# A change to a kernel

A Trainium2 kernel in Tile. Each change is traced through the code before it is run; then its result is given, and at the end why.

## The inputs

From the reference program:

~~~python
D_MODEL = 2048
BATCH = 1
SEQ = 256
DEPTH = 1
PLE_DIM = 256
CONV_WIDTH = D_MODEL // 2
CONV_K = 3
HG_DK = 128
HG_DV = 128
HG_HEADS = (D_MODEL // 2) // HG_DV
CHUNK = 32
D_FF = ((8 * D_MODEL // 3 + 127) // 128) * 128
LN_EPS = 1e-5
RMS_EPS = 1e-6
ALPHA = (2.0 * DEPTH) ** 0.25
BETA = (8.0 * DEPTH) ** -0.25
MIX_SIZES = (CONV_WIDTH,) * 3 + (HG_HEADS * HG_DK,) * 2 + (HG_HEADS * HG_DV,) * 2 + (D_MODEL,) * 2
MIX_COLS = sum(MIX_SIZES)
kernel_name = "hybrid_conv_hgrn2_macaron_deepnorm"
_drawn_inputs = setup_inputs
def setup_inputs(seed: int = 0) -> dict:
    key = jax.random.key(seed)
    ks = jax.random.split(key, 18)
    nrm = lambda k, shape, scale: jax.random.normal(k, shape, jnp.float32) * scale
    L = DEPTH
    return {
        "x": nrm(ks[0], (BATCH, SEQ, D_MODEL), 1.0),
        "p": nrm(ks[1], (L, BATCH, SEQ, PLE_DIM), 1.0),
        "ln_g": 1.0 + nrm(ks[2], (L, 4, D_MODEL), 0.02),
        "ln_b": nrm(ks[3], (L, 4, D_MODEL), 0.02),
        "ffn1_w_in": nrm(ks[4], (L, D_MODEL, 2 * D_FF), D_MODEL ** -0.5),
        "ffn1_w_out": nrm(ks[5], (L, D_FF, D_MODEL), BETA * D_FF ** -0.5),
        "mix_w_in": nrm(ks[6], (L, D_MODEL, MIX_COLS), D_MODEL ** -0.5),
        "conv_w": nrm(ks[7], (L, CONV_K, CONV_WIDTH), CONV_K ** -0.5),
        "hg_lower_bound": nrm(ks[8], (L + 1, HG_HEADS * HG_DK), 0.1),
        "hg_norm_w": 1.0 + nrm(ks[9], (L, HG_DV), 0.02),
        "branch_w_conv": nrm(ks[10], (L, CONV_WIDTH, D_MODEL), BETA * CONV_WIDTH ** -0.5),
        "branch_w_hgrn": nrm(ks[11], (L, HG_HEADS * HG_DV, D_MODEL), BETA * (HG_HEADS * HG_DV) ** -0.5),
        "mix_w_out": nrm(ks[12], (L, D_MODEL, D_MODEL), BETA * D_MODEL ** -0.5),
        "ffn2_w_in": nrm(ks[13], (L, D_MODEL, 2 * D_FF), D_MODEL ** -0.5),
        "ffn2_w_out": nrm(ks[14], (L, D_FF, D_MODEL), BETA * D_FF ** -0.5),
        "ple_w_gate": nrm(ks[15], (L, D_MODEL, D_MODEL), D_MODEL ** -0.5),
        "ple_w_proj": nrm(ks[16], (L, PLE_DIM, D_MODEL), BETA * PLE_DIM ** -0.5),
    }
def setup_inputs(seed=0):
    import zlib
    import numpy as np
    out = dict(_drawn_inputs(seed))
    spreads = {}
    factors = {'hg_lower_bound': 8.0, 'hg_norm_w': 8.0}
    for name, (base, spread) in spreads.items():
        noise = np.random.default_rng([zlib.crc32(name.encode()), seed]).standard_normal(out[name].shape)
        drawn = base * np.exp(spread * noise) if base else spread * noise
        out[name] = __import__('jax').numpy.asarray(drawn.astype(out[name].dtype))
    for name, factor in factors.items():
        out[name] = (out[name] * factor).astype(out[name].dtype)
    return out
~~~

## The kernel

This version passes the check below. Parts that the changes do not touch are left out, as marked.

~~~python
from bisect import insort
from collections import deque
from contextlib import ExitStack, nullcontext
import concourse.bass as bass
import concourse.tile as tile
from concourse import mybir
from concourse._compat import with_exitstack
from concourse.masks import make_identity
F32 = mybir.dt.float32
F32R = mybir.dt.float32r
I32 = mybir.dt.int32
AF = mybir.ActivationFunctionType
ALU = mybir.AluOpType
PSUM = bass.MemoryType.PSUM
P = 128
D = 2048
S = 256
NT = 2
DFF = 5504
CW = 1024
CC = 512
KG = 2
NRAW = 4
NMAIN = 6
SPLIT = (8, 8)
# ... lines 26 to 32 stand in the diff
class Stat:
    def __init__(self):
        self.parts = {}
    def get(self, t, k):
        h, l = self.parts[t, k // 4]
        return h[:, k % 4, :], l[:, k % 4, :]
class Unit:
    def __init__(self, stat, w, row, nk, col, width, epi, split=SPLIT):
        self.stat, self.w, self.row, self.nk = stat, w, row, nk
        self.col, self.width, self.epi = col, width, epi
        self.blocks = []
        k = 0
        for n in split:
            end = min(nk, k + n)
# ... lines 47 to 52 stand in the diff
                 ffn2_w_in, ffn2_w_out, ple_w_gate, ple_w_proj, out):
    nc = tc.nc
    def pool(name, bufs=1, **kw):
        return ctx.enter_context(tc.tile_pool(name=name, bufs=bufs, **kw))
    low = pool("low", side="left")
    wp = pool("wp", side="left")
    op = pool("op", side="left")
    const = pool("const", side="right")
    res = pool("res", side="right")
# ... lines 62 to 78 stand in the diff
    gate = {}
    background = deque()
    def defer(delay, fn):
        insort(later, (state["tick"] + delay, fn), key=lambda e: e[0])
    def step_background():
        while background:
# ... lines 85 to 87 left out
            except StopIteration:
                background.popleft()
        return False
    def tick():
        state["tick"] += 1
        while later and later[0][0] <= state["tick"]:
            later.pop(0)[1]()
        step_background()
    def drain():
        while later or background:
            if later:
                later.pop(0)[1]()
            else:
                step_background()
    def need(stat, t, k):
        while (t, k // 4) not in stat.parts:
            if later:
                later.pop(0)[1]()
            elif not step_background():
                raise AssertionError("operand never made")
        return stat.get(t, k)
    def gated(part):
        ins, n = gate.get(part, (None, 0))
        gate[part] = (ins, n - 1)
        return tc.issue_after(ins) if n > 0 else nullcontext()
    def settle(c):
        while c in unsettled:
            later.pop(0)[1]()
# ... lines 116 to 119 left out
    xt = [res.tile([P, D], F32, tag=f"x{t}", name=f"x{t}") for t in range(NT)]
# ... lines 121 to 124 left out
    def load_x(t, c):
        nc.sync.dma_start(xt[t][:, c * CC : (c + 1) * CC], xin[t][:, c * CC : (c + 1) * CC])
    masks = {}
    for b in (1, 2, 4, 8, 16, 32, 64):
        n = 64 // b
        m = const.tile([P, n, b], F32, tag=f"mask{b}", name=f"mask{b}")
        nc.gpsimd.memset(m, 1.0)
        nc.gpsimd.affine_select(out=m, in_=m, compare_op=ALU.is_ge, fill=0.0, base=0,
                                pattern=[[-2 * b, n], [0, b]], channel_multiplier=1)
# ... lines 134 to 146 stand in the diff
        lf = l[:, :nb, :].rearrange("p a b -> p (a b)")
        nc.scalar.copy(hf, src)
        nc.vector.tensor_tensor(out=lf, in0=src, in1=hf.bitcast(F32), op=ALU.subtract)
        stat.parts[t, g] = (h, l)
    def to_stat(stat, t, g, src, nb, tag):
        tp = transposed(src, nb)
        halves(stat, t, g, tp[:, : nb * P], nb, tag)
    def turn_blocks(dst, src, nb):
        cols = src[:, : nb * P].rearrange("p (a b c) -> p a b c", b=4, c=32)
        for q in range(4):
            for b in range(4):
                nc.vector.transpose(dst[32 * b : 32 * b + 32, :nb, 32 * q : 32 * q + 32], cols[32 * q : 32 * q + 32, :, b, :])
    def to_stat_blocks(stat, t, g, src, nb, tag):
# ... lines 160 to 165 stand in the diff
            stats[t] = st.tile([P, 4, 6], F32, tag="bn", name="bn", bufs=2)
        nc.vector.bn_stats(stats[t][:, c, :], xt[t][:, c * CC : (c + 1) * CC])
    def rsqrt_of(v, n, mul, add):
        w = st.tile([P, n], F32, tag=f"w{n}", name="w", bufs=4)
        m = st.tile([P, n], F32, tag=f"n{n}", name="m", bufs=4)
        r = st.tile([P, n], F32, tag=f"r{n}", name="r", bufs=4)
        u = st.tile([P, n], F32, tag=f"u{n}", name="u", bufs=4)
        nc.vector.tensor_scalar(out=w, in0=v, scalar1=4.0 * mul, scalar2=4.0 * add, op0=ALU.mult, op1=ALU.add)
        nc.scalar.activation(r, w, AF.Sqrt)
        nc.vector.tensor_scalar(out=m, in0=v, scalar1=-4.0 * mul, scalar2=-4.0 * add, op0=ALU.mult, op1=ALU.add)
        nc.vector.reciprocal(r, r)
        if n == 1:
            nc.vector.scalar_tensor_tensor(out=u, in0=r, scalar=m, in1=r, op0=ALU.mult, op1=ALU.mult)
        else:
            nc.vector.tensor_tensor(out=u, in0=r, in1=r, op=ALU.mult)
            nc.vector.tensor_tensor(out=u, in0=u, in1=m, op=ALU.mult)
        nc.vector.scalar_tensor_tensor(out=r, in0=u, scalar=3.0, in1=r, op0=ALU.add, op1=ALU.mult)
        return r
    def moments(t, scale):
        mv = st.tile([P, 2], F32, tag="mv", name="mv", bufs=2)
        nc.vector.bn_aggr(mv, stats[t])
        return mv[:, 0:1], rsqrt_of(mv[:, 1:2], 1, 1.0, LN_EPS / scale ** 2)
    def affine_rows(i, c, ts):
        gb = rp.tile([P, KG, CC], F32, tag="raw", name="gb", bufs=NRAW)
        for a, src in enumerate((ln_g, ln_b)):
            nc.sync.dma_start(gb[:, a, :], src[0, i : i + 1, c * CC : (c + 1) * CC].broadcast_to([P, CC]))
        def apply():
            for t in ts:
                xc = xt[t][:, c * CC : (c + 1) * CC]
                nc.vector.tensor_tensor(out=xc, in0=xc, in1=gb[:, 0, :], op=ALU.mult)
                nc.vector.tensor_tensor(out=xc, in0=xc, in1=gb[:, 1, :], op=ALU.add)
            unsettled.remove(c)
        defer(4, apply)
# ... lines 199 to 206 stand in the diff
                k = i * 16 + 4 * c + a
# ... lines 208 to 217 stand in the diff
            for c in range(4):
                unsettled.add(c)
                defer(40 + 20 * c, lambda c=c: affine_rows(i, c, range(NT)))
    def layer_norm_out(t, gb):
        mean, r = moments(t, 1.0)
        for c in range(4):
            xc = xt[t][:, c * CC : (c + 1) * CC]
            nc.vector.scalar_tensor_tensor(out=xc, in0=xc, scalar=mean, in1=gb[c], op0=ALU.subtract, op1=ALU.mult)
            nc.vector.scalar_tensor_tensor(out=xc, in0=xc, scalar=r, in1=gb[4 + c], op0=ALU.mult, op1=ALU.add)
# ... lines 227 to 263 stand in the diff
    ffn(x0, w1i, w1o, 0, x1)
    wm = mix_w_in[0]
    lb = const.tile([P, 8], F32, name="lb")
    oml = const.tile([P, 8], F32, name="oml")
    cw = const.tile([P, 24], F32, name="cw")
    def small_loads():
        gb = st.tile([96, P], F32, tag="junk", name="gbr", bufs=1)
        nc.sync.dma_start(gb[0:48, :], ln_g[0, 0:3, :].rearrange("i (k c) -> (i k) c", c=P))
        nc.sync.dma_start(gb[48:96, :], ln_b[0, 0:3, :].rearrange("i (k c) -> (i k) c", c=P))
        nc.sync.dma_start(rows[0:16, :], hg_lower_bound.rearrange("r (h d) -> (r h) d", d=P))
        nc.sync.dma_start(rows[16:40, :], conv_w[0].rearrange("k (b c) -> (k b) c", c=P))
        nc.sync.dma_start(normw, hg_norm_w.broadcast_to([P, P]))
        pin = [st.tile([P, CC], F32, tag="h", name="pin", bufs=3) for t in range(NT)]
# ... lines 277 to 283 stand in the diff
                tp = transposed(pin[t], 2)
                ph = low.tile([P, 2, P], F32R, tag=f"ph{t}", name="ph")
                pl = low.tile([P, 2, P], F32R, tag=f"pl{t}", name="pl")
                hf = ph.rearrange("p a b -> p (a b)")
                nc.scalar.copy(hf, tp[:, :256])
                nc.vector.tensor_tensor(out=pl.rearrange("p a b -> p (a b)"), in0=tp[:, :256],
                                        in1=hf.bitcast(F32), op=ALU.subtract)
# ... lines 291 to 297 stand in the diff
        nc.vector.tensor_copy(both, tp[:, :16])
        nc.vector.tensor_copy(cw, tp[:, 16:40])
        nc.vector.tensor_tensor(out=top, in0=both[:, :8], in1=both[:, 8:], op=ALU.max)
        nc.vector.tensor_tensor(out=both[:, :8], in0=both[:, :8], in1=top, op=ALU.subtract)
        nc.vector.tensor_tensor(out=both[:, 8:], in0=both[:, 8:], in1=top, op=ALU.subtract)
        nc.scalar.activation(both, both, AF.Exp)
        nc.vector.tensor_tensor(out=top, in0=both[:, :8], in1=both[:, 8:], op=ALU.add)
        nc.vector.reciprocal(top, top)
        nc.vector.tensor_tensor(out=lb, in0=both[:, :8], in1=top, op=ALU.mult)
        nc.vector.tensor_tensor(out=oml, in0=both[:, 8:], in1=top, op=ALU.mult)
    def hgrn(j, ys, qT, fT, kT, v, sg):
        AT = rtile([P, 4, NT, P], F32, tag="AT", name="AT")
        suf = rtile([P, 4, S], F32, tag="suf", name="suf")
        kb = rtile([P, 4, S], F32, tag="kb", name="kb")
# ... lines 312 to 318 stand in the diff
        yield
        nc.vector.tensor_tensor(out=AT.rearrange("p h t c -> p (h t) c"),
                                in0=ident.unsqueeze(1).to_broadcast([P, 8, P]),
                                in1=dg[:, :8].unsqueeze(2).to_broadcast([P, 8, P]), op=ALU.mult)
        nc.gpsimd.tensor_copy(kb, kT)
        yield
        for b in (1, 2, 4, 8, 16, 32, 64):
# ... lines 326 to 333 left out
            qd = rtile([P, 4, NT, 64], F32, tag="qd", name="qd", bufs=2)
            nc.vector.tensor_tensor(out=qd.rearrange("p h t (n b) -> p (h t n) b", b=b), in0=q_r, in1=f_r, op=ALU.mult)
            if b > 1:
                kd_l, kd_r = lr(kb)
                nc.vector.tensor_tensor(out=kd_l, in0=k_l, in1=s_l, op=ALU.mult)
                kd = kb
# ... lines 340 to 346 stand in the diff
                                     qd[:, h, t, :], start=True, stop=True)
            tot_r = f_r[:, :, b - 1 : b].to_broadcast([P, 4 * n, b])
            tot_l = f_l[:, :, b - 1 : b].to_broadcast([P, 4 * n, b])
            nc.vector.tensor_tensor(out=s_l, in0=s_l, in1=tot_r, op=ALU.mult)
            yield
            nc.vector.tensor_tensor(out=f_r, in0=f_r, in1=tot_l, op=ALU.mult)
            yield
            a_r = AT.rearrange("p h t (n two b) -> p (h t) n two b", two=2, b=b)[:, :, :, 1, :]
            nc.vector.copy_predicated(
                a_r, masks[b].bitcast(I32).unsqueeze(1).to_broadcast([P, 8, 64 // b, b]),
                gp.rearrange("p (a n b) -> p a n b", a=8, b=b))
            yield
        qd = rtile([P, 4, P], F32, tag="qd", name="qd", bufs=2)
        nc.vector.tensor_tensor(out=qd, in0=qT[:, :, P:], in1=fT[:, :, P:], op=ALU.mult)
# ... lines 361 to 374 stand in the diff
                    nc.tensor.matmul(po[:, c], AT[:, h, 0, :], v[0][:, c], start=True, stop=True)
                else:
                    nc.tensor.matmul(po[:, c], A01[:, h, :], v[0][:, c], start=True, stop=False)
                    nc.tensor.matmul(po[:, c], AT[:, h, 1, :], v[1][:, c], start=False, stop=True)
            yield
            ss = st.tile([P, 4], F32, tag="ss", name="ss", bufs=2)
            junk = st.tile([P, P], F32, tag="junk", name="junk", bufs=1)
            for h in range(4):
                nc.scalar.activation(junk, po[:, h * P : (h + 1) * P], AF.Square, accum_out=ss[:, h : h + 1])
            r = rsqrt_of(ss, 4, 1.0 / P, RMS_EPS)
            yield
            y = st.tile([P, CC], F32, tag="h", name="y", bufs=3)
            for h in range(4):
                c = slice(h * P, (h + 1) * P)
                nc.vector.scalar_tensor_tensor(out=y[:, c], in0=po[:, c], scalar=r[:, h : h + 1], in1=sg[t][:, c],
                                               op0=ALU.mult, op1=ALU.mult)
            yield
            yield
            to_stat(ys, t, j, y, 4, "g")
            yield
    ya, yb = Stat(), Stat()
    def hgrn_units(j):
        hold = {}
        v, sg = {}, {}
        def epi_f(t, acc):
# ... lines 400 to 402 left out
            s = st.tile([P, CC], F32, tag="h", name="s", bufs=3)
            nc.scalar.activation(s, acc, AF.Sigmoid)
            def fn():
                cols = slice(t * P, (t + 1) * P)
                tp = transposed(s, 4)
                for h in range(4):
                    i = 4 * j + h
                    nc.vector.tensor_scalar(out=hold["f"][:, h, cols], in0=tp[:, h * P : (h + 1) * P],
                                            scalar1=oml[:, i : i + 1], scalar2=lb[:, i : i + 1],
                                            op0=ALU.mult, op1=ALU.add)
                nc.vector.tensor_scalar(out=hold["k"][:, :, cols], in0=hold["f"][:, :, cols], scalar1=-1.0, scalar2=1.0,
                                        op0=ALU.mult, op1=ALU.add)
            defer(3, fn)
        def epi_q(t, acc):
            s = st.tile([P, CC], F32, tag="h", name="s", bufs=3)
            nc.scalar.activation(s, acc, AF.Silu)
            def fn():
                tp = transposed(s, 4)
                nc.scalar.copy(hold["q"][:, :, t * P : (t + 1) * P], tp.rearrange("p (h c) -> p h c", h=4))
            defer(3, fn)
        def epi_v(t, acc):
            v[t] = rtile([P, CC], F32, tag=f"v{t}", name="v")
            nc.scalar.copy(v[t], acc)
        def epi_g(t, acc):
            sg[t] = rtile([P, CC], F32, tag=f"sg{t}", name="sg")
            nc.scalar.activation(sg[t], acc, AF.Silu)
            sv = sg[t].rearrange("p (h c) -> p h c", h=4)
            nc.vector.tensor_tensor(out=sv, in0=sv, in1=normw.unsqueeze(1).to_broadcast([P, 4, P]), op=ALU.mult)
            if t == 1:
                background.append(hgrn(j, yb, hold["q"], hold["f"], hold["k"], v, sg))
        for base, epi in ((4 * CW, epi_f), (3 * CW, epi_q), (5 * CW, epi_v), (6 * CW, epi_g)):
            units.append(Unit(x1, wm, 0, 16, base + j * CC, CC, epi, split=LONG if j == 0 and epi is epi_f else SPLIT))
    def conv_units(j):
        cst, hold = {}, {}
        def epi_c(t, acc):
            cst[t] = st.tile([P, CC], F32, tag="silu", name="cst", bufs=2)
            nc.scalar.copy(cst[t], acc)
        def epi_h(t, acc):
# ... lines 441 to 444 left out
            u = st.tile([P, CC], F32, tag="h", name="u", bufs=3)
            nc.vector.tensor_tensor(out=u, in0=cst[t], in1=acc, op=ALU.mult)
            def fn():
                uT, cT = hold["u"], hold["c"]
                tp = transposed(u, 4)
                nc.scalar.copy(uT[:, :, 2 + t * P : 2 + (t + 1) * P], tp.rearrange("p (h c) -> p h c", h=4))
                for h in range(4):
                    i = 4 * j + h
                    o = cT[:, h, t * P : (t + 1) * P]
                    nc.vector.tensor_scalar(out=o, in0=uT[:, h, t * P : (t + 1) * P], scalar1=cw[:, i : i + 1],
                                            scalar2=None, op0=ALU.mult)
                    for kk in (1, 2):
                        nc.vector.scalar_tensor_tensor(out=o, in0=uT[:, h, kk + t * P : kk + (t + 1) * P],
                                                       scalar=cw[:, 8 * kk + i : 8 * kk + i + 1], in1=o,
                                                       op0=ALU.mult, op1=ALU.add)
            defer(3, fn)
        def epi_b(t, acc):
            b = st.tile([P, CC], F32, tag="h", name="b", bufs=3)
            nc.scalar.copy(b, acc)
            def fn():
                tp = transposed(b, 4)
                z = st.tile([P, CC], F32, tag="h", name="z", bufs=3)
                zv = z.rearrange("p (h c) -> p h c", h=4)
                nc.vector.tensor_tensor(out=zv, in0=tp.rearrange("p (h c) -> p h c", h=4), in1=hold["c"][:, :, t * P : (t + 1) * P], op=ALU.mult)
                halves(ya, t, j, z, 4, "g")
            defer(3, fn)
        for base, epi in ((CW, epi_c), (2 * CW, epi_h), (0, epi_b)):
            units.append(Unit(x1, wm, 0, 16, base + j * CC, CC, epi))
    units.append(("hgrn", small_inputs))
# ... lines 474 to 477 left out
    ms = Stat()
    mc = {}
    def gate_units(c, first):
        sig = {}
        def epi_s(t, acc):
            sig[t] = st.tile([P, CC], F32, tag="silu", name="sig", bufs=2)
            nc.scalar.activation(sig[t], acc, AF.Sigmoid)
        def epi_y(t, acc):
            if first:
                mc[t, c] = rtile([P, CC], tag=f"m{t}{c}", name="m")
                nc.vector.tensor_tensor(out=mc[t, c], in0=sig[t], in1=acc, op=ALU.mult)
            else:
                m = mc[t, c]
                nc.vector.tensor_tensor(out=sig[t], in0=sig[t], in1=acc, op=ALU.mult)
                nc.vector.tensor_tensor(out=m, in0=m, in1=sig[t], op=ALU.add)
                turn = to_stat_blocks if c < 3 else to_stat
                defer(2, lambda: turn(ms, t, c, m, 4, "g" if c < 2 else "m"))
        base = 7 * CW if first else 7 * CW + D
        units.append(Unit(x1, wm, 0, 16, base + c * CC, CC, epi_s))
        units.append(Unit(ya if first else yb, (branch_w_conv if first else branch_w_hgrn)[0], 0, 8, c * CC, CC, epi_y))
    units.append(("merge", drain))
# ... lines 499 to 502 left out
    for c in range(4):
        def epi_m(t, acc, c=c):
            settle(c)
            xc = xt[t][:, c * CC : (c + 1) * CC]
            nc.vector.scalar_tensor_tensor(out=xc, in0=xc, scalar=ALPHA, in1=acc, op0=ALU.mult, op1=ALU.add)
            ln_stat(t, c)
            if c == 3:
                layer_norm(t, 1, 1.0, x2)
        units.append(Unit(ms, mix_w_out[0], 0, 16, c * CC, CC, epi_m, split=LATE if c == 3 else SPLIT))
    units.append(("ffn2", lambda: None))
    ffn(x2, ffn2_w_in[0], ffn2_w_out[0], 2, x3)
    pst = Stat()
    gb3 = []
    pp = {}
    units.append(("ple", lambda: None))
    for c in range(4):
        def epi_p(t, acc, c=c):
            pp[t, c] = rtile([P, CC], tag=f"p{t}{c}", name="pp")
            nc.scalar.copy(pp[t, c], acc)
        units.append(Unit(pst, ple_w_proj[0], 0, 2, c * CC, CC, epi_p))
    for c in range(4):
        def epi_s(t, acc, c=c):
            settle(c)
            xc = xt[t][:, c * CC : (c + 1) * CC]
            sig = st.tile([P, CC], F32, tag="silu", name="sig", bufs=2)
            nc.scalar.activation(sig, acc, AF.Sigmoid)
            nc.vector.tensor_tensor(out=sig, in0=sig, in1=pp[t, c], op=ALU.mult)
            nc.vector.scalar_tensor_tensor(out=xc, in0=xc, scalar=ALPHA, in1=sig, op0=ALU.mult, op1=ALU.add)
            ln_stat(t, c)
            if c == 1 and t == 0:
                for a, src in enumerate((ln_g, ln_b)):
                    for cc in range(4):
                        w = rtile([P, CC], tag=f"gb{a}{cc}", name="gb")
                        nc.sync.dma_start(w, src[0, 3:4, cc * CC : (cc + 1) * CC].broadcast_to([P, CC]))
                        gb3.append(w)
            if c == 3:
                layer_norm_out(t, gb3)
# ... lines 540 to 636 stand in the diff
def kernel(**inputs):
    import numpy as _np
    import concourse.bacc as _bacc
    import concourse.tile as _tile
# ... lines 641 to 644 left out
    for name in _INS:
        a = _np.ascontiguousarray(inputs[name])
        arrays[f"in_{name}_dram"] = a
        args.append(nc.dram_tensor(f"in_{name}_dram", a.shape, _mybir.dt.from_np(a.dtype), kind="ExternalInput").ap())
    for i, (shape, dtype) in enumerate(_OUTS):
        dt = _mybir.dt.from_np(_np.dtype(dtype))
        args.append(nc.dram_tensor(f"out_{i}_dram", shape, dt, kind="ExternalOutput").ap())
# ... lines 652 to 654 left out
    got = tuple(r.results[0][f"out_{i}_dram"] for i in range(len(_OUTS)))
    return got[0]
~~~

## The check

Each version is built for the chip and then run in the instruction-level simulator with its race detector on. The run must end, and the outputs must be finite and agree with the reference within bounds. A version can fail by a data race, a semaphore race, a deadlock, NaN or inf, wrong values, a read of memory that it has not written, or a refusal by the build. The simulator fills memory that was never written with NaN and refuses most reads of bytes that still belong to an earlier tile. Tile gives a tile its slot at its first write; tiles of one tag take their slots in the order in which the code first writes them, while other ready work may be reordered; a deadlock over slots is found when the kernel is built.

## Change 1, to the kernel above

~~~diff
--- before.py
+++ after.py
@@ -26,7 +26,9 @@
 EARLY = (4, 4, 8)
 LATE = (4, 12)
 LONG = (12, 4)
-EXTRA = {"ffn1": 4, "hgrn": 0, "merge": 0, "ffn2": 3, "ple": 1}
+EXTRA = {"ffn1": 0, "hgrn": 0, "merge": 0, "ffn2": 0, "ple": 1}
+NSRAW = 5
+BANKS = {"ffn1": (7, 1, 0), "ffn2": (7, 1, 0)}
 ALPHA = 2.0 ** 0.25
 LN_EPS = 1e-5
 RMS_EPS = 1e-6
@@ -47,6 +49,31 @@
             if k < end:
                 self.blocks.append([list(range(i, min(end, i + KG))) for i in range(k, end, KG)])
             k = end
+class Quad:
+    def __init__(self, stat, w, cols, width, after):
+        self.stat, self.w, self.cols, self.width, self.after = stat, w, cols, width, after
+        self.els = []
+        for s in range(2):
+            lo, hi = (2 * s, 2 * s + 1), (4 + 2 * s, 5 + 2 * s)
+            n0, n1 = (8 + 4 * s, 9 + 4 * s), (10 + 4 * s, 11 + 4 * s)
+            k11, k12, k21, k22 = ((self, s, n) for n in ("11", "12", "21", "22"))
+            step = {
+                "11": dict(src=k11, use=[("p1", 0, lo)]),
+                "t1": dict(src=k11, add=k12, use=[("p5", "s1", lo)]),
+                "22": dict(src=k22, use=[("p3", "s4", lo)]),
+                "t3": dict(src=k12, add=k22, use=[("p7", "s3", lo)], free=[k12]),
+                "t2": dict(src=k11, add=k22, use=[("p6", "s2", lo)], drop=[k22]),
+                "21": dict(src=k21, use=[("p2", 0, hi)]),
+                "t4": dict(src=k11, add=k21, use=[("p4", 1, hi)], drop=[k21], free=[k11]),
+            }
+            for n, ks in (("a0", n0), ("a1", n1)):
+                step[n] = dict(load=[(ks, 0)], use=[("p2", 0, ks), ("p4", 1, ks)])
+            for n, ks in (("u0", n0), ("u1", n1)):
+                step[n] = dict(load=[(ks, 1)], use=[("p3", "d", ks), ("p5", 1, ks)])
+            step["11"]["sums"] = [(k12, lo, 1), (k22, hi, 1), (k21, hi, 0), (k11, lo, 0)]
+            order = "11 u0 t1 u1 22 t3 a0 t2 a1 21 t4".split()
+            for n in order:
+                self.els.append(dict(step[n], name=n, step=s))
 @with_exitstack
 def hybrid_layer(ctx: ExitStack, tc: tile.TileContext, x, p, ln_g, ln_b, ffn1_w_in, ffn1_w_out, mix_w_in,
                  conv_w, hg_lower_bound, hg_norm_w, branch_w_conv, branch_w_hgrn, mix_w_out,
@@ -62,17 +89,29 @@
     rp = pool("rp", side="right")
     st = pool("st", side="right")
     region = {}
+    held = {}
     def open_region(kind):
         if "ctx" in region:
             region.pop("ctx").close()
         region["ctx"] = ExitStack()
         region["kind"] = kind
+        held.update(sraw=0, freed=0)
         region["pool"] = region["ctx"].enter_context(tc.tile_pool(name=kind, bufs=1, side="left", reuse_waits="tile"))
+        region["high"] = region["ctx"].enter_context(tc.tile_pool(name=kind + "h", bufs=1, side="right", reuse_waits="tile"))
+        banks = BANKS.get(kind, (4, 2, 2))
+        if banks != region.get("banks"):
+            if "psum" in region:
+                region["psum"].close()
+            region["psum"] = ExitStack()
+            region["banks"] = banks
+            for n, b in zip("ath", banks):
+                if b:
+                    region[n] = region["psum"].enter_context(
+                        tc.tile_pool(name="ps_" + n, bufs=b, space=PSUM, reuse_waits="tile"))
     def rtile(shape, dtype=F32, **kw):
         return region["pool"].tile(shape, dtype, **kw)
-    ps_a = pool("ps_a", 4, space=PSUM)
-    ps_t = pool("ps_t", 2, space=PSUM)
-    ps_h = pool("ps_h", 2, space=PSUM)
+    def ptile(kind, name):
+        return region[kind].tile([P, CC], F32, tag="bank", name=name)
     state = {"tick": 0}
     later = []
     unsettled = set()
@@ -134,13 +173,13 @@
         nc.gpsimd.affine_select(out=m, in_=m, compare_op=ALU.is_ge, fill=0.0, base=b - 1,
                                 pattern=[[2 * b, n], [0, b]], channel_multiplier=-1)
         masks[b] = m
-    def transposed(src, nb):
-        tp = ps_t.tile([P, CC], F32, tag="tp", name="tp")
+    def transposed(src, nb, kind="t"):
+        tp = ptile(kind, "tp")
         for i in range(nb):
             state["turned"] = nc.tensor.transpose(tp[:, i * P : (i + 1) * P], src[:, i * P : (i + 1) * P], ident).ins
         return tp
     def halves(stat, t, g, src, nb, tag):
-        where, bufs = (region["pool"], 4) if tag == "m" else (op, 8)
+        where, bufs = {"m": (region["pool"], 4), "s": (region["pool"], 6)}.get(tag, (op, 8))
         h = where.tile([P, 4, P], F32R, tag=tag + "h", name=tag + "h", bufs=bufs)
         l = where.tile([P, 4, P], F32R, tag=tag + "l", name=tag + "l", bufs=bufs)
         hf = h[:, :nb, :].rearrange("p a b -> p (a b)")
@@ -160,6 +199,42 @@
         y = rtile([P, 4, P], F32, tag="hT", name="hT", bufs=2)
         turn_blocks(y, src, nb)
         halves(stat, t, g, y[:, :nb, :].rearrange("p a b -> p (a b)"), nb, tag)
+    plain = {}
+    def high(name):
+        held["sraw"] += 1
+        return region["high"].tile([P, KG, CC], F32, tag="sraw", name=name, bufs=NSRAW)
+    def plain_tile(t, c):
+        if c % 2 == 0:
+            plain[t, c // 2] = high("yT")
+        return plain[t, c // 2][:, c % 2, :]
+    def difference(a, b, o):
+        nc.vector.tensor_tensor(out=o, in0=a, in1=b, op=ALU.subtract)
+    def sums(stat):
+        x1, x2, d = plain[0, 0], plain[1, 0], high("s3")
+        x11, x12, x21, x22, s3 = x1[:, 0, :], x1[:, 1, :], x2[:, 0, :], x2[:, 1, :], d[:, 0, :]
+        s1, s2, s4 = x21, x11, x12
+        def made(key, g, src):
+            halves(stat, key, g, src, 4, "s")
+        def third():
+            difference(x11, x21, s3)
+            made("s3", 0, s3)
+        def first():
+            difference(x21, x22, s1)
+            made("s1", 0, s1)
+        def second():
+            difference(s1, x11, s2)
+            made("s2", 0, s2)
+        def fourth():
+            nc.vector.tensor_tensor(out=s4, in0=x12, in1=s2, op=ALU.add)
+            made("s4", 0, s4)
+        def delta(c):
+            a = plain[0, 1][:, c % 2, :]
+            difference(a, plain[1, 1][:, c % 2, :], a)
+            made("d", c, a)
+            if c == 3:
+                held["freed"] += 5
+        for i, fn in enumerate((third, first, second, fourth, lambda: delta(2), lambda: delta(3))):
+            defer(2 + 2 * i, fn)
     stats = {}
     def ln_stat(t, c):
         if c == 0:
@@ -199,8 +274,8 @@
     def layer_norm(t, i, scale, stat):
         mean, r = moments(t, scale)
         def operand(c, xc):
-            y = st.tile([P, CC], F32, tag="silu", name="y", bufs=2)
-            tp = transposed(xc, 4)
+            y = plain_tile(t, c) if stat is x2 else st.tile([P, CC], F32, tag="silu", name="y", bufs=2)
+            tp = transposed(xc, 4, "a" if stat is x2 else "t")
             if t == 0 and c < 2:
                 gate["pe"] = state["turned"], 1
             for a in range(4):
@@ -208,10 +283,12 @@
                 nc.scalar.activation(y[:, a * P : (a + 1) * P], tp[:, a * P : (a + 1) * P], AF.Identity,
                                      bias=gbT[:, 48 + k : 49 + k], scale=gbT[:, k : k + 1])
             halves(stat, t, c, y, 4, "x")
+            if stat is x2 and (t, c) == (NT - 1, 3):
+                sums(stat)
         for c in range(4):
             xc = xt[t][:, c * CC : (c + 1) * CC]
             norm = nc.vector.tensor_scalar(out=xc, in0=xc, scalar1=mean, scalar2=r, op0=ALU.subtract, op1=ALU.mult)
-            defer((6 if t == 0 else 4) + c, lambda c=c, xc=xc: operand(c, xc))
+            defer((4 if t else 7 if stat is x2 else 6) + c, lambda c=c, xc=xc: operand(c, xc))
             if c == 1 and t == 0:
                 gate["lo"] = norm.ins, 2
         if t == NT - 1:
@@ -227,37 +304,85 @@
             nc.sync.dma_start(out[0, t * P : (t + 1) * P, c * CC : (c + 1) * CC], xc)
     units = []
     def ffn(xs, w_in, w_out, ln_i, nxt):
-        parts = [(0, 16), (16, 16), (32, 11)]
-        for pi, (k0, nk) in enumerate(parts):
-            g = Stat()
-            ff0 = k0 * P
-            ncols = nk * P
-            for ci, c0 in enumerate(range(0, ncols, CC)):
-                w = min(CC, ncols - c0)
-                silu = {}
-                def epi_a(t, acc, silu=silu, w=w):
-                    silu[t] = st.tile([P, CC], F32, tag="silu", name="silu", bufs=2)
-                    nc.scalar.activation(silu[t][:, :w], acc, AF.Silu)
-                def epi_u(t, acc, silu=silu, w=w, ci=ci, g=g):
-                    h = st.tile([P, CC], F32, tag="h", name="h", bufs=3)
-                    nc.vector.tensor_tensor(out=h[:, :w], in0=silu[t][:, :w], in1=acc, op=ALU.mult)
-                    defer(2, lambda: to_stat_blocks(g, t, ci, h, w // P, "g"))
-                units.append(Unit(xs, w_in, 0, 16, ff0 + c0, w, epi_a, split=(LONG if ln_i else EARLY) if pi + ci == 0 else SPLIT))
-                units.append(Unit(xs, w_in, 0, 16, DFF + ff0 + c0, w, epi_u))
-            for c in range(4):
-                def epi_o(t, acc, c=c, pi=pi):
-                    settle(c)
-                    xc = xt[t][:, c * CC : (c + 1) * CC]
-                    if pi == 0:
-                        nc.vector.scalar_tensor_tensor(out=xc, in0=xc, scalar=2.0 * ALPHA, in1=acc,
-                                                       op0=ALU.mult, op1=ALU.add)
-                    else:
-                        nc.vector.tensor_tensor(out=xc, in0=xc, in1=acc, op=ALU.add)
-                    if pi == 2:
-                        ln_stat(t, c)
-                        if c == 3:
-                            layer_norm(t, ln_i, 0.5, nxt)
-                units.append(Unit(g, w_out, ff0, nk, c * CC, CC, epi_o, split=(12,) if (pi == 2 and c == 3) else SPLIT))
+        parts = [range(0, 2), range(2, 4), range(4, 6), range(6, 8), range(8, 11)]
+        gs = [Stat() for _ in parts]
+        def turn(g, t, ci, h, w):
+            defer(3, lambda: to_stat(g, t, ci, h, w // P, "g"))
+        def in_units(ch, g, ci):
+            c0 = ch * CC
+            w = min(CC, DFF - c0)
+            if w == CC and ch > 0:
+                made = {}
+                def work(tag):
+                    return st.tile([P, CC], F32, tag=tag, name=tag, bufs=2 if tag == "silu" else 3)
+                def both(o, a, b, op):
+                    nc.vector.tensor_tensor(out=o, in0=a, in1=b, op=op)
+                def after(el, ps):
+                    if el["step"] == 0:
+                        return
+                    if el["name"] == "11":
+                        made["c11"] = work("h")
+                        nc.scalar.copy(made["c11"], ps["p1"])
+                    elif el["name"] == "22":
+                        made["c12"] = work("silu")
+                        nc.scalar.copy(made["c12"], ps["p3"])
+                        both(made["c12"], made["c12"], ps["p5"], ALU.add)
+                    elif el["name"] == "t2":
+                        made["e"], made["c22"] = work("silu"), work("h")
+                        e = made["e"]
+                        both(e, made["c11"], ps["p6"], ALU.add)
+                        both(made["c12"], made["c12"], e, ALU.subtract)
+                        both(e, e, ps["p7"], ALU.add)
+                        both(made["c22"], ps["p5"], e, ALU.subtract)
+                    elif el["name"] == "21":
+                        h = made["c11"]
+                        both(h, h, ps["p2"], ALU.add)
+                        nc.scalar.activation(h, h, AF.Silu)
+                        both(h, h, made["c12"], ALU.mult)
+                        turn(g, 0, ci, h, CC)
+                    elif el["name"] == "t4":
+                        e = made["e"]
+                        both(e, e, ps["p4"], ALU.add)
+                        nc.scalar.activation(e, e, AF.Silu)
+                        both(e, e, made["c22"], ALU.mult)
+                        turn(g, 1, ci, e, CC)
+                units.append(Quad(xs, w_in, (c0, DFF + c0), CC, after))
+                return
+            silu = {}
+            def epi_a(t, acc):
+                silu[t] = st.tile([P, CC], F32, tag="silu", name="silu", bufs=2)
+                nc.scalar.activation(silu[t][:, :w], acc, AF.Silu)
+            def epi_u(t, acc):
+                h = st.tile([P, CC], F32, tag="h", name="h", bufs=3)
+                nc.vector.tensor_tensor(out=h[:, :w], in0=silu[t][:, :w], in1=acc, op=ALU.mult)
+                turn(g, t, ci, h, w)
+            units.append(Unit(xs, w_in, 0, 16, c0, w, epi_a, split=(LONG if ln_i else EARLY) if ch == 0 else SPLIT))
+            units.append(Unit(xs, w_in, 0, 16, DFF + c0, w, epi_u))
+        def out_unit(pi, c):
+            chunks, last = parts[pi], pi == len(parts) - 1
+            row = chunks[0] * CC
+            nk = min(DFF - row, len(chunks) * CC) // P
+            def epi_o(t, acc):
+                settle(c)
+                xc = xt[t][:, c * CC : (c + 1) * CC]
+                if pi == 0:
+                    nc.vector.scalar_tensor_tensor(out=xc, in0=xc, scalar=2.0 * ALPHA, in1=acc,
+                                                   op0=ALU.mult, op1=ALU.add)
+                else:
+                    nc.vector.tensor_tensor(out=xc, in0=xc, in1=acc, op=ALU.add)
+                if last:
+                    ln_stat(t, c)
+                    if c == 3:
+                        layer_norm(t, ln_i, 0.5, nxt)
+            units.append(Unit(gs[pi], w_out, row, nk, c * CC, CC, epi_o, split=(12,) if last and c == 3 else SPLIT))
+        for pi, chunks in enumerate(parts):
+            for ci, ch in enumerate(chunks):
+                in_units(ch, gs[pi], ci)
+                if pi and ci < 2:
+                    out_unit(pi - 1, 2 * ci)
+                    out_unit(pi - 1, 2 * ci + 1)
+        for c in range(4):
+            out_unit(len(parts) - 1, c)
     x0, x1, x2, x3 = Stat(), Stat(), Stat(), Stat()
     w1i, w1o = ffn1_w_in[0], ffn1_w_out[0]
     units.append(("ffn1", lambda: None))
@@ -277,7 +402,7 @@
         for t in range(NT):
             nc.sync.dma_start(pin[t][:, :256], p[0, 0, t * P : (t + 1) * P, :])
         def place():
-            tp = ps_t.tile([P, CC], F32, tag="tp", name="tp")
+            tp = ptile("t", "tp")
             nc.tensor.transpose(tp[:, :96], gb, ident[:96, :96])
             nc.vector.tensor_copy(gbT, tp[:, :96])
             for t in range(NT):
@@ -291,7 +416,7 @@
                 pst.parts[t, 0] = (ph, pl)
         defer(8, place)
     def small_inputs():
-        tp = ps_t.tile([P, CC], F32, tag="tp", name="tp")
+        tp = ptile("t", "tp")
         nc.tensor.transpose(tp[:, :40], rows, ident[:40, :40])
         both = const.tile([P, 16], F32, name="both")
         top = const.tile([P, 8], F32, name="top")
@@ -312,7 +437,7 @@
         nc.gpsimd.memset(suf, 1.0)
         nc.vector.tensor_tensor(out=kb, in0=qT, in1=kT, op=ALU.mult)
         yield
-        dg = ps_h.tile([P, CC], F32, tag="hg", name="dg")
+        dg = ptile("h", "dg")
         for h in range(4):
             for t in range(NT):
                 nc.tensor.matmul(dg[:, h * 2 + t : h * 2 + t + 1], kb[:, h, t * P : (t + 1) * P], ones, start=True, stop=True)
@@ -340,7 +465,7 @@
             else:
                 kd = kT
             yield
-            gp = ps_h.tile([P, CC], F32, tag="hg", name="gp")
+            gp = ptile("h", "gp")
             for h in range(4):
                 for t in range(NT):
                     nc.tensor.matmul(gp[:, (h * 2 + t) * 64 : (h * 2 + t + 1) * 64], kd[:, h, t * P : (t + 1) * P],
@@ -361,14 +486,14 @@
         nc.vector.tensor_tensor(out=kb[:, :, :P], in0=kT[:, :, :P], in1=suf[:, :, :P], op=ALU.mult)
         A01 = suf[:, :, :P]
         yield
-        gp = ps_h.tile([P, CC], F32, tag="hg", name="gp")
+        gp = ptile("h", "gp")
         for h in range(4):
             nc.tensor.matmul(gp[:, h * P : (h + 1) * P], kb[:, h, :P], qd[:, h, :], start=True, stop=True)
         yield
         nc.scalar.copy(A01, gp.rearrange("p (h c) -> p h c", h=4))
         yield
         for t in range(NT):
-            po = ps_h.tile([P, CC], F32, tag="hg", name="po")
+            po = ptile("h", "po")
             for h in range(4):
                 c = slice(h * P, (h + 1) * P)
                 if t == 0:
@@ -540,97 +665,179 @@
         units.append(Unit(x3, ple_w_gate[0], 0, 16, c * CC, CC, epi_s,
                           split=LATE if c == 3 else LONG if c == 0 else SPLIT))
     plan = []
+    loads = {"raw": deque(), "sraw": deque()}
     for u in units:
-        if not isinstance(u, Unit):
+        if isinstance(u, tuple):
             kind, n = u[0], EXTRA[u[0]]
+            continue
+        if isinstance(u, Quad):
+            for el in u.els:
+                for key, ks, n in el.get("sums", ()):
+                    loads["sraw"].append((key, kind, u.w, ks[0] * P, 2, u.cols[n], u.width))
+                if "load" in el:
+                    (ks, n), = el["load"]
+                    el["src"] = len(plan)
+                    el["free"] = [len(plan)]
+                    loads["raw"].append((len(plan), kind, u.w, ks[0] * P, 2, u.cols[n], u.width))
+                plan.append(dict(el, n=2, w=u.width, where="main"))
             continue
         for blk in u.blocks:
             for ks in blk:
                 i = len(plan)
-                plan.append((u, ks, kind if (i + 1) * n // (NMAIN + n) > i * n // (NMAIN + n) else "main"))
+                where = kind if (i + 1) * n // (NMAIN + n) > i * n // (NMAIN + n) else "main"
+                loads["raw"].append((i, kind, u.w, u.row + ks[0] * P, len(ks), u.col, u.width))
+                plan.append(dict(src=i, free=[i], n=len(ks), w=u.width, where=where))
     raws, pairs = {}, {}
-    cur = {"dma": 0, "split": 0}
+    cur = {"cast": 0, "split": 0}
+    used = {"raw": 0, "sraw": 0}
     room = dict(EXTRA, main=NMAIN)
-    def weight_dma():
-        i = cur["dma"]
-        u, ks, _ = plan[i]
-        raw = rp.tile([P, KG, CC], F32, tag="raw", name="raw", bufs=NRAW)
-        r0 = u.row + ks[0] * P
-        src = u.w[r0 : r0 + len(ks) * P, u.col : u.col + u.width].rearrange("(a p) c -> p a c", p=P)
-        nc.sync.dma_start(raw[:, : len(ks), : u.width], src)
-        raws[i] = raw
-        cur["dma"] += 1
-    def weight_split():
-        i = cur["split"]
-        u, ks, where = plan[i]
-        n, w = len(ks), u.width
-        raw = raws.pop(i)
+    def weight_dma(ring="raw"):
+        key, _, w, r0, n, col, width = loads[ring].popleft()
+        if ring == "raw":
+            raw = rp.tile([P, KG, CC], F32, tag="raw", name="raw", bufs=NRAW)
+            used["raw"] += 1
+        else:
+            raw = high("sraw")
+        src = w[r0 : r0 + n * P, col : col + width].rearrange("(a p) c -> p a c", p=P)
+        nc.sync.dma_start(raw[:, :n, :width], src)
+        raws[key] = raw
+    def may_load(ring):
+        if not loads[ring]:
+            return False
+        if ring == "raw":
+            return used["raw"] < NRAW
+        return loads[ring][0][1] == region["kind"] and 5 <= held["freed"] and held["sraw"] - held["freed"] < NSRAW
+    def drop(keys):
+        for key in keys:
+            del raws[key]
+            if isinstance(key, int):
+                used["raw"] -= 1
+            else:
+                held["freed"] += 1
+    def weight_cast():
+        el = plan[cur["cast"]]
+        n, w, where = el["n"], el["w"], el["where"]
+        raw = raws[el["src"]]
+        if "add" in el:
+            nc.vector.tensor_tensor(out=raw[:, :n, :w], in0=raw[:, :n, :w], in1=raws[el["add"]][:, :n, :w], op=ALU.add)
+            drop(el.get("drop", ()))
         slots, bufs = (wp, NMAIN) if where == "main" else (region["pool"], EXTRA[where])
         h = slots.tile([P, KG, CC], F32R, tag="wh", name="wh", bufs=bufs)
         l = slots.tile([P, KG, CC], F32R, tag="wl", name="wl", bufs=bufs)
         room[where] -= 1
         nc.scalar.copy(h[:, :n, :w], raw[:, :n, :w])
+        pairs[cur["cast"]] = (h, l)
+        cur["cast"] += 1
+    def weight_split():
+        i = cur["split"]
+        el = plan[i]
+        n, w = el["n"], el["w"]
+        h, l = pairs[i]
+        raw = raws[el["src"]]
         with gated("lo"):
             nc.vector.tensor_tensor(out=l[:, :n, :w], in0=raw[:, :n, :w], in1=h[:, :n, :w].bitcast(F32), op=ALU.subtract)
-        pairs[i] = (h, l)
+        drop(el.get("free", ()))
         cur["split"] += 1
+    def castable():
+        i = cur["cast"]
+        if i == len(plan) or i > cur["split"] + 1:
+            return False
+        el = plan[i]
+        return (el["src"] in raws and el.get("add", el["src"]) in raws and room[el["where"]]
+                and el["where"] in ("main", region["kind"]))
     def feed():
-        n = len(plan)
         while True:
-            if cur["dma"] < n and cur["dma"] < cur["split"] + NRAW:
+            if may_load("sraw"):
+                weight_dma("sraw")
+            elif may_load("raw"):
                 weight_dma()
-            elif (cur["split"] < cur["dma"] and room[plan[cur["split"]][2]]
-                  and plan[cur["split"]][2] in ("main", region["kind"])):
+            elif castable():
+                weight_cast()
+            elif cur["split"] < cur["cast"]:
                 weight_split()
             else:
                 return
-    region["kind"] = ""
-    warm = ps_h.tile([P, CC], F32, tag="hg", name="warm")
+    open_region(units[0][0])
+    warm = ptile("a", "warm")
     for _ in range(6):
         nc.tensor.matmul(warm[:, :P], ident, ident, start=True, stop=True)
+    def first_operand(t, c):
+        tp = transposed(xt[t][:, c * CC : (c + 1) * CC], 4, "a")
+        halves(x0, t, c, tp, 4, "x")
+        nc.scalar.copy(plain_tile(t, c), tp)
+        if (t, c) == (NT - 1, 3):
+            sums(x0)
     for c in range(4):
         for t in range(NT):
             load_x(t, c)
-            defer(0, lambda t=t, c=c: to_stat(x0, t, c, xt[t][:, c * CC : (c + 1) * CC], 4, "x"))
+            defer(0, lambda t=t, c=c: first_operand(t, c))
             if c < 2:
                 weight_dma()
     defer(12, small_loads)
+    def consumed(i):
+        pairs.pop(i)
+        room[plan[i]["where"]] += 1
+        feed()
+    def passes(acc, stat, t, k, w, a, first, last):
+        (wh, wl), n = pairs[w], plan[w]["w"]
+        sh, sl = need(stat, t, k)
+        with gated("pe"):
+            nc.tensor.matmul(acc, sh, wh[:, a, :n], start=first, stop=False)
+        nc.tensor.matmul(acc, sh, wl[:, a, :n], start=False, stop=False)
+        nc.tensor.matmul(acc, sl, wh[:, a, :n], start=False, stop=last)
+    def run_unit(u, gi):
+        accs = {}
+        for bi, blk in enumerate(u.blocks):
+            for t in range(NT):
+                if bi == 0:
+                    accs[t] = ptile("a", "acc")
+                acc = accs[t][:, : u.width]
+                for ii, ks in enumerate(blk):
+                    tick()
+                    for a, k in enumerate(ks):
+                        passes(acc, u.stat, t, k, gi + ii, a, k == 0, k == u.nk - 1)
+                    if t == NT - 1:
+                        consumed(gi + ii)
+                if bi == len(u.blocks) - 1:
+                    u.epi(t, acc)
+            gi += len(blk)
+        return gi
+    def run_quad(u, gi):
+        left = {}
+        for el in u.els:
+            for bank, _, ks in el["use"]:
+                left[bank] = left.get(bank, 0) + len(ks)
+        ps = {}
+        for el in u.els:
+            for bank, t, ks in el["use"]:
+                tick()
+                first = bank not in ps
+                if first:
+                    ps[bank] = ptile("a", bank)
+                for a, k in enumerate(ks):
+                    left[bank] -= 1
+                    passes(ps[bank], u.stat, t, k, gi, a, first and a == 0, left[bank] == 0)
+            consumed(gi)
+            u.after(el, ps)
+            gi += 1
+        return gi
     gi = 0
     for u in units:
-        if not isinstance(u, Unit):
+        if isinstance(u, Unit):
+            gi = run_unit(u, gi)
+        elif isinstance(u, Quad):
+            gi = run_quad(u, gi)
+        else:
             if u[0] == "merge":
                 u[1]()
-            open_region(u[0])
+            if region["kind"] != u[0]:
+                open_region(u[0])
             if u[0] != "merge":
                 u[1]()
             feed()
-            continue
-        accs = {}
-        nblk = len(u.blocks)
-        for bi, blk in enumerate(u.blocks):
-            for t in range(NT):
-                if bi == 0:
-                    accs[t] = ps_a.tile([P, CC], F32, tag="acc", name="acc")
-                acc = accs[t][:, : u.width]
-                for ii, ks in enumerate(blk):
-                    tick()
-                    wh, wl = pairs[gi + ii]
-                    for a, k in enumerate(ks):
-                        sh, sl = need(u.stat, t, k)
-                        first, last = k == 0, k == u.nk - 1
-                        with gated("pe"):
-                            nc.tensor.matmul(acc, sh, wh[:, a, : u.width], start=first, stop=False)
-                        nc.tensor.matmul(acc, sh, wl[:, a, : u.width], start=False, stop=False)
-                        nc.tensor.matmul(acc, sl, wh[:, a, : u.width], start=False, stop=last)
-                    if t == NT - 1:
-                        pairs.pop(gi + ii)
-                        room[plan[gi + ii][2]] += 1
-                        feed()
-                if bi == nblk - 1:
-                    u.epi(t, acc)
-            gi += len(blk)
     drain()
     region.pop("ctx").close()
+    region.pop("psum").close()
 _INS = ['x', 'p', 'ln_g', 'ln_b', 'ffn1_w_in', 'ffn1_w_out', 'mix_w_in', 'conv_w', 'hg_lower_bound', 'hg_norm_w',
         'branch_w_conv', 'branch_w_hgrn', 'mix_w_out', 'ffn2_w_in', 'ffn2_w_out', 'ple_w_gate', 'ple_w_proj']
 _OUTS = [((1, 256, 2048), 'float32')]
~~~

### Trace

**Step 1, hunks in order.**
- Constants: EXTRA for ffn1 and ffn2 become 0. NSRAW=5 and the BANKS splits are added.
- `Quad`: 2 steps of 11 elements, banks p1 to p7.
- Regions: a right-side pool for tag `sraw`; PSUM pools reopened when the bank split changes; `ptile` with tag `bank`.
- `transposed`, `halves`: a `kind` argument, and tag "s" with 6 buffers in the region.
- `plain`, `high`, `sums`: operand sums made in place.
- `layer_norm`: x2 uses plain tiles, bank kind "a" and delay 7.
- `ffn`: 5 parts, quads for chunks 1 to 9, `to_stat` instead of blocks.
- Weights: two load rings, cast and split separated, `drop` counts.
- Runner: `first_operand`, `run_unit`, `run_quad`.

**Step 2, algebra.** Does the quad compute both column halves? Let A be x tiles (t, group 0 or 1) and B the weights. The sums are s1=A21−A22, s2=s1−A11, s3=A11−A21, s4=A12+s2. In place, t1=B11+B12, t3=B12+B22, t2=t1+B22, t4=t2+B21.
- Winograd's form with A12 and A22 negated, B21 negated, and column 2 of B negated leaves B22 positive. It gives C11=p1+p2, C21=p1+p6+p7+p4, C12=p3+p5−(p1+p6), C22=p5−(p1+p6+p7).
- The code: e=c11+p6, c12=p3+p5−e, e+=p7, c22=p5−e, c11+=p2, e+=p4. All agree.
- K tiles 8 to 15: a0/a1 add X1·W0 to p2 and X2·W0 to p4. u0/u1 add (X1−X2)·W1 to p3 and X2·W1 to p5, so C12 gets X1·W1 and C22 gets X2·W1.
- Keys: "d" is stored at c=2,3, and k=8..15 gives k//4=2,3. The s operands sit at group 0, and lo is 0..3.

The values are right.

**Step 3, are banks complete when read?** The order is `11 u0 t1 u1 22 t3 a0 t2 a1 21 t4`. At step 1, p1 ends at 11; p5 at u1; p3 at 22; p7 at t3; p6 at t2; p2 at 21; p4 at t4. Each `after` branch reads only finished banks. `first and a == 0` starts each bank once, and `left[bank] == 0` stops it. Every bank is a separate tile, so no `first_mm` clears another group. Each vector operation has one PSUM input, which is the Trainium skill's limit.

**Step 4, in-place sums.** Order: third (x11−x21 into d), first (overwrites x21), second (overwrites x11), fourth (overwrites x12). Each overwritten value has already been used, and each `made` follows its own difference. High tiles number 4 yT plus s3, which is 5=NSRAW. Tag "s" makes s3, s1, s2, s4, d2, d3, which is 6 buffers.

**Step 5, can x2's plain tiles land in the merge region?** The last merge unit uses LATE (4,12), so after t=0's epilogue at tick T, t=1 takes 6 ticks. Operand t=0, c=0 is due at T+7, the first ffn2 tick, after `open_region`. `settle` cannot pop it early, because `unsettled` was already empty at the merge `drain`. t=1 runs at T+10 to T+13, so (1,3) is last and calls `sums` with all four plain tiles made. The delay of 7 closes this.

**Step 6, raw aliasing.** Can a cast overwrite a raw that a split has yet to read? `i > cur["split"] + 1` lets cast lead, so element i may be cast with split i−1 pending. t1 (2) against 11 (0): split 0 is done. t3 (5) rewrites k12 after t1's cast read it. t2 (7) against t1 (2) is far apart. t4 (10) drops k21 while 21 (9) has k21 as src. If split 9 is pending, `del raws[key]` comes before `raws[el["src"]]` and the build raises KeyError. This needs two free rooms in one `feed`.

**Step 7, do two rooms ever occur?** At start 6 casts fill main, and each `consumed` adds one room. `feed` then casts one, room is 0, and splits catch up until split=cast. At t4's cast, therefore, split is 10 unless an earlier cast stalled for raws.
- First quad: element 16 is cast after element 10 is consumed, at tick 23. In ffn1 the operands run at tick 1, so deltas end at tick 13 and freed=5. In ffn2 `sums` runs at local tick 7 and the last delta at 19. Both precede 23.
- Steady sraw: 5 slots hold k12, k22, k21, k11 and the next k12. t3's split admits k22', t2's cast k21', t4's cast k11', t4's split the following k12. Thus "11'" finds k11' at once, because `may_load("sraw")` is tested first.
- In a quad the raw ring refills on the splits of u0, u1, a0 and a1. `where` is "main" throughout ffn, and ple's extras concern Units only.

Room stays at 1, and the suspicion does not come true.

**Step 8, ring resets.** `held.update(sraw=0, freed=0)` at region opening: chunk 10 is a Unit of width 384, so all quads are consumed first. The kind test in `may_load` holds ffn2's sraw loads back.

**Step 9, slots.** Tag g: part pi holds 4 groups and the next part adds 4 before out units 2 and 3 finish, 8 in all. The last part has 6. Tag silu: c12 and e, with c12 dead after 21 and e after its turn. Tag h: c11 and c22 of 3. Pins at tick 12 are placed at 20, before the first h at 28. PSUM 7+1 and 4+2+2 make 8 banks; a next quad's p1 follows reads written earlier. The `gb` of `affine_rows` also takes a raw slot and may wait for u0', which follows 11', which needs an sraw DMA coded later. That DMA has another tag and may be scheduled first, so no cycle closes.

**Step 10, PSUM pools.** The hgrn generators hold "h" tiles across yields, but `drain` ends them before merge opens. Later closures call `ptile` at run time. ffn1 and ffn2 use only "a" and "t".

**Step 11, space.** In ffn: wp 49152, op 65536, low about 4612, res 16384, rp 16384, st about 11312 and const about 3456 give about 166836. The region adds s 24576 and sraw 20480, total 211892 against about 212,800, before small padding. That is tight. As a comparison, the hgrn region holds AT, suf, kb, qd×2, f, k, q, v, sg, u and c, about 45088 by the printed shapes, against 45056 here. Some allocations are left out, so this closes by estimate only.

**Step 12, weighing.** No step ends in a fault. The riskiest access is the split of "21" against t4's drop of k21, closed by `room[where] -= 1` keeping one cast per `feed`. Space is the remaining doubt. The forecast is a pass.

Verdict before the run: it passes the check (chance of passing: 79 in 100).

### Result

The version passed the check. It also gave the right result on a Trainium2 chip.

## Why change 1 passed

A near version was refused by the build:

~~~text
AssertionError: tensor_tensor: in0 and in1 cannot both be in PSUM; an instruction reads at most one non-scalar input from PSUM (copy one to SBUF first)
  line 822, in hybrid_layer: gi = run_quad(u, gi)
  line 814, in run_quad: u.after(el, ps)
  line 325, in after: both(made["c12"], ps["p5"], ps["p3"], ALU.add)
  line 319, in both: nc.vector.tensor_tensor(out=o, in0=a, in1=b, op=op)
~~~

From that version to this one (the hunks that bear on the fault; 6 others are left out):

~~~diff
--- before.py
+++ after.py
@@ -321,17 +321,21 @@
                     if el["step"] == 0:
                         return
-                    if el["name"] == "22":
+                    if el["name"] == "11":
+                        made["c11"] = work("h")
+                        nc.scalar.copy(made["c11"], ps["p1"])
+                    elif el["name"] == "22":
                         made["c12"] = work("silu")
-                        both(made["c12"], ps["p5"], ps["p3"], ALU.add)
+                        nc.scalar.copy(made["c12"], ps["p3"])
+                        both(made["c12"], made["c12"], ps["p5"], ALU.add)
                     elif el["name"] == "t2":
                         made["e"], made["c22"] = work("silu"), work("h")
                         e = made["e"]
-                        both(e, ps["p1"], ps["p6"], ALU.add)
+                        both(e, made["c11"], ps["p6"], ALU.add)
                         both(made["c12"], made["c12"], e, ALU.subtract)
                         both(e, e, ps["p7"], ALU.add)
                         both(made["c22"], ps["p5"], e, ALU.subtract)
                     elif el["name"] == "21":
-                        h = made["c11"] = work("h")
-                        both(h, ps["p1"], ps["p2"], ALU.add)
+                        h = made["c11"]
+                        both(h, h, ps["p2"], ALU.add)
                         nc.scalar.activation(h, h, AF.Silu)
                         both(h, h, made["c12"], ALU.mult)
~~~

The place easiest to break is the quad epilogue, because seven products sit in separate PSUM banks and must be combined pairwise by the Vector engine.

The Trainium skill's PSUM page states the rule: a VectorE instruction takes at most one tensor input from PSUM. The build message enforces it: "an instruction reads at most one non-scalar input from PSUM (copy one to SBUF first)".

The near version broke it at `both(made["c12"], ps["p5"], ps["p3"], ALU.add)`, the call the message names. It also paired p1 with p6 and p1 with p2; the build stopped before those calls, so they were not run.

The passing version keeps the rule with two ScalarE copies. `nc.scalar.copy(made["c11"], ps["p1"])` runs after "11" of step 1, when p1 is complete, and serves both p1 pairs. `nc.scalar.copy(made["c12"], ps["p3"])` runs after "22", when p3 is complete. Every later `both` then has one PSUM input or none: p5, p6, p7, p5, p2 and p4 in turn.

The skill adds that hardware reads the second PSUM input as zeros with no error. The near version therefore would likely have given wrong values on a chip; not run.

The trace in hindsight. The forecast was right. Step 3 decided it: it checks that each bank is finished before its `after` branch and that "Each vector operation has one PSUM input". Step 2's algebra recounts correctly for all four blocks. Step 7's ticks 23, 13 and 19 recount, as do step 11's sums of 211892 and 45088. 

Step 11 rested on an estimate, since some allocations are left out, and step 9's `gb` argument rested on reordering that the scheduler may make. The successful build settles both the space doubt and the slot-cycle doubt for this version. Step 6's pending-split suspicion was closed by reasoning in step 7, and the completed build agrees with that.

To carry over. When a change combines several matmul results that stay in PSUM, list the two inputs of every Vector elementwise call and check that at most one is a PSUM tile, the other having been copied to SBUF after its bank was complete.
